# A change to a kernel

A Trainium2 kernel in Tile. Each change is traced through the code before it is run; then its result is given, and at the end why.

## The inputs

From the reference program:

~~~python
D_MODEL = 2048
BATCH = 1
SEQ = 512
DEPTH = 2
NORM_EPS = 1e-6
BLOCK = 128
LRU_WIDTH = 1024
LRU_BLOCKS = 8
LRU_BLOCK_DIM = LRU_WIDTH // LRU_BLOCKS
CONV_WIDTH = 4
LRU_C = 8.0
SWA_Q_HEADS = 16
SWA_KV_HEADS = 2
SWA_HEAD_DIM = 64
SWA_GROUP = SWA_Q_HEADS // SWA_KV_HEADS
SWA_WIDTH = SWA_Q_HEADS * SWA_HEAD_DIM
SWA_KV_WIDTH = SWA_KV_HEADS * SWA_HEAD_DIM
WINDOW = 128
EVEN_SPLITS = [LRU_WIDTH, LRU_WIDTH, SWA_WIDTH, SWA_KV_WIDTH, SWA_KV_WIDTH, SWA_WIDTH]
EVEN_IN = sum(EVEN_SPLITS)
EVEN_MIX = LRU_WIDTH + SWA_WIDTH
MLA_HEADS = 8
MLA_Q_RANK = 768
MLA_KV_RANK = 512
MLA_NOPE = 128
MLA_ROPE = 64
MLA_V = 128
MLA_WIDTH = MLA_HEADS * MLA_V
ROPE_THETA = 10000.0
DIFF_HEADS = 8
DIFF_QK = 64
DIFF_V = 2 * DIFF_QK
DIFF_QK_WIDTH = DIFF_HEADS * 2 * DIFF_QK
DIFF_WIDTH = DIFF_HEADS * DIFF_V
DIFF_LAYER_IDX = 1
DIFF_LAMBDA_INIT = 0.8 - 0.6 * math.exp(-0.3 * DIFF_LAYER_IDX)
ODD_IN = sum(ODD_SPLITS)
ODD_MIX = MLA_WIDTH + DIFF_WIDTH
~~~

The reference program's inputs, by name, type and shape:

~~~text
x: float32 [1, 512, 2048]
norm_gains: float32 [2, 2048]
final_norm_gain: float32 [2048]
l0_w_in: float32 [2048, 4352]
l0_conv_w: float32 [4, 1024]
l0_conv_b: float32 [1024]
l0_gate_x_w: float32 [8, 128, 128]
l0_gate_x_b: float32 [8, 128]
l0_gate_a_w: float32 [8, 128, 128]
l0_gate_a_b: float32 [8, 128]
l0_lru_lambda: float32 [1024]
l0_sinks: float32 [16]
l0_w_out: float32 [2048, 2048]
l1_w_in: float32 [2048, 6464]
l1_q_norm: float32 [768]
l1_w_uq: float32 [768, 1536]
l1_kv_norm: float32 [512]
l1_w_ukv: float32 [512, 2048]
l1_lambda_q1: float32 [64]
l1_lambda_k1: float32 [64]
l1_lambda_q2: float32 [64]
l1_lambda_k2: float32 [64]
l1_subln: float32 [128]
l1_w_out: float32 [2048, 2048]
~~~

## The kernel

This version passes the check below. Parts that the changes do not touch are left out, as marked.

~~~python
import math
from contextlib import ExitStack
import numpy as np
import concourse.bass as bass
from concourse import mybir
from concourse._compat import with_exitstack
F32 = mybir.dt.float32
F32R = mybir.dt.float32r
AF = mybir.ActivationFunctionType
ALU = mybir.AluOpType
AX = mybir.AxisListType
P = 128
S = 512
D = 2048
KT = D // P
NB = S // P
EPS = 1e-6
NEG = -1e30
LAMBDA_INIT = 0.8 - 0.6 * math.exp(-0.3)
NSLOT = 76
WARM = 9
DEBUG = False
XPAD = 128
C_G0, C_G1, C_GF = 0, 16, 32
C_CW = 48
C_CB = C_CW + 32
C_GXB = C_CB + 8
C_GAB = C_GXB + 8
C_LAM = C_GAB + 8
C_SINK = C_LAM + 8
C_QN = C_SINK + 16
C_KVN = C_QN + 6
C_SUB = C_KVN + 4
C_SGN = C_SUB + 1
C_DL = C_SGN + 1
NSM = C_DL + 256
class Engine:
    def __init__(self, plan, name, engine, cost):
        self.plan, self.name, self.engine, self.cost = plan, name, engine, cost
    def __getattr__(self, op):
        f = getattr(self.engine, op)
        def call(*args, **kw):
            aps = [a for a in list(args) + list(kw.values()) if hasattr(a, "tensor")]
            outs = [kw[k] for k in ("out", "accum_out") if k in kw]
            if "out" not in kw:
                outs.append(args[0])
            if op == "tensor_tensor_reduce":
                outs.append(args[-1])
            self.plan.note(self.name, self.cost(op, args, kw), outs, aps)
            return f(*args, **kw)
        return call
def _free(ap):
    n = 1
    for d in ap.shape[1:]:
        n *= d
    return n
class Plan:
    HOP = 0.25
    def __init__(self):
        self.now = 0.0
        self.free_at = {}
        self.ready = {}
        self.read = {}
        self.writer = {}
        self.tasks = []
        self.n = 0
        self.busy = False
        self.table = None
# ... lines 69 to 90 left out
    def pe_cost(self, op, args, kw):
        if op == "transpose":
            return 0.108
        rhs = args[2]
        n = _free(rhs)
        if rhs.dtype == F32R:
            return 0.003 + (n / 2400.0 if n >= 256 else 0.213)
        return 0.006 + max(n, 64) * 4 / 2400.0
    TABLES = {AF.Exp: "e", AF.Sigmoid: "s", AF.Sqrt: "q", AF.Silu: "u"}
    def act_cost(self, op, args, kw):
        c = 0.1 + _free(args[1]) / 1200.0
        if "accum_out" in kw:
            c += 0.09
        t = self.TABLES.get(args[2])
        if args[2] == AF.Tanh and self.table not in ("e", "s", "u"):
            t = "s"
        if t and t != self.table:
            self.table = t
            c += 1.3
        return c
    def dve_cost(self, op, args, kw):
        n = _free(args[1] if len(args) > 1 and hasattr(args[1], "shape") else args[0])
        if op == "reciprocal":
            return 0.1 + n * 6.25e-3
        if op in ("tensor_scalar", "tensor_copy", "memset"):
            return 0.13 + n * 0.52e-3
        return 0.08 + n * 1.04e-3
    def dma_cost(self, op, args, kw):
        if op == "dma_start":
            return _free(args[0]) * args[0].shape[0] * 4 / 355e3
        return 0.15
    def reuse(self, new, old):
        o = old.tensor.name
        self.read[new.tensor.name] = max(self.read.get(o, 0.0), self.ready.get(o, 0.0))
    def after(self, *aps):
        return max(self.ready.get(a.tensor.name, 0.0) for a in aps)
    def spawn(self, gen, at=0.0):
        self.n += 1
        self.tasks.append((at, self.n, gen))
    def _run(self, task):
        self.tasks.remove(task)
        try:
            t = next(task[2])
        except StopIteration:
            return
        self.tasks.append((t, task[1], task[2]))
    def tick(self):
        if self.busy:
            return
        self.busy = True
        while True:
            due = [t for t in self.tasks if t[0] <= self.now]
            if not due:
                break
            self._run(min(due, key=lambda t: t[:2]))
        self.busy = False
    def until(self, cond):
        while not cond():
            t = min(self.tasks, key=lambda t: t[:2])
            self.now = max(self.now, t[0])
            self._run(t)
@with_exitstack
def trunk_kernel(ctx: ExitStack, tc, xT, w0, w0o, wg, w1, w1u, wuq, wuk, wuv, w1o, small, cst, outT):
    plan = Plan()
# ... lines 155 to 160 left out
    after = plan.after
    cp = ctx.enter_context(tc.tile_pool(name="const", bufs=1))
    wp = ctx.enter_context(tc.tile_pool(name="wts", bufs=3))
    gp = ctx.enter_context(tc.tile_pool(name="gatew", bufs=2))
    bp = ctx.enter_context(tc.tile_pool(name="work", bufs=NSLOT))
    tp = ctx.enter_context(tc.tile_pool(name="tiny", bufs=24))
    ps = ctx.enter_context(tc.tile_pool(name="psum", bufs=2, space=bass.MemoryType.PSUM))
    dp = ctx.enter_context(tc.tile_pool(name="scratch", bufs=1, space=bass.MemoryType.DRAM))
    ET = mybir.EngineType
    ctx.enter_context(tc.manual_schedule(engines={ET.PE, ET.Activation, ET.DVE}))
    count = [0]
    def nm(s):
        count[0] += 1
        return f"{s}_{count[0]}"
    def wk(name, dt=F32):
        return bp.tile([P, S], dt, name=nm(name), tag="w")[:, :]
    def tiny(n, name="t", dt=F32):
        return tp.tile([P, n], dt, name=nm(name), tag="tiny" if dt == F32 else "tinyr")[:, :]
    def const(n, name, dt=F32):
        return cp.tile([P, n], dt, name=nm(name))[:, :]
    banks = {t: [0.0, 0.0] for t in ("mm", "o", "sc", "pt")}
    def bank(tag):
        t = min(banks[tag])
        banks[tag].remove(t)
        plan.now = max(plan.now, t)
        return ps.tile([P, S], F32, name=nm(tag), tag=tag, bufs=2)[:, :]
    def take(tag, out):
        while not banks[tag] or min(banks[tag]) > plan.now:
            yield max(plan.now + 0.2, min(banks[tag], default=0.0))
        out.append(bank(tag))
    def give(tag, t):
        banks[tag].append(max(plan.read[t.tensor.name], plan.ready[t.tensor.name]) + 0.1)
    def mm(out, lhsT, rhs, start, stop):
        pe.matmul(out, lhsT, rhs, start=start, stop=stop, skip_group_check=True)
    def transposes(out, in_, blocks):
        for b in blocks:
            c = slice(b * P, (b + 1) * P)
            pe.transpose(out[:, c], in_[:, c], ident)
    def high(dst, src):
        act.activation(dst, src, AF.Copy)
    def low(dst, src, h):
        dve.tensor_tensor(dst, src, h.bitcast(F32), ALU.subtract)
    def split(src, gain=None):
        h, l = wk("sh", F32R), wk("sl", F32R)
        if gain is None:
            high(h, src)
            low(l, src, h)
        else:
            act.activation(h, src, AF.Identity, scale=gain)
            dve.scalar_tensor_tensor(l, src, gain, h.bitcast(F32), ALU.mult, ALU.subtract)
        return h, l
    def mm3(out, wh, wl, x, start, stop):
        mm(out, wh, x[0], start, False)
        mm(out, wh, x[1], False, False)
        mm(out, wl, x[0], False, stop)
    pieces = []
    state = {"dma": 0, "split": 0}
    slots = {"wr": [], "wh": [], "wl": []}
    class Piece:
        ahead = 2
        def __init__(self, src, n, kept=False):
            self.src, self.n, self.kept = src, n, kept
            self.i = len(pieces)
            pieces.append(self)
        def slot(self, tag, dt):
            t = wp.tile([P, 1024], dt, name=nm(tag), tag=tag)[:, :]
            used = slots[tag]
            if len(used) >= 3:
                plan.reuse(t, used[-3])
            used.append(t)
            return t
        def load(self):
            self.raw = self.slot("wr", F32)
            sync.dma_start(self.raw[:, : self.n], self.src)
# ... lines 235 to 245 left out
        def want(self):
            last = len(pieces) - 1
            while state["split"] <= min(self.i + 2, last):
                while state["dma"] <= min(state["split"] + self.ahead, last):
                    pieces[state["dma"]].load()
                    state["dma"] += 1
                pieces[state["split"]].split()
                state["split"] += 1
        def get(self, off, n):
            h, l = self.parts[off // S]
            return h[:, off % S : off % S + n], l[:, off % S : off % S + n]
    class Sum(Piece):
        ahead = 3
        def __init__(self, srcs, others=(), into=0, wide=True):
            super().__init__(None, 1024)
            self.srcs, self.others, self.into, self.wide = srcs, others, into, wide
# ... lines 262 to 290 left out
    jobs = []
    class Job:
        def __init__(self, parts, X, done, pre=None, norm=None, tag="mm", block=None, half=None):
            self.parts, self.X, self.done, self.pre, self.norm = parts, X, done, pre, norm
            self.tag, self.block, self.half = tag, block, half
            self.acc = None
            jobs.append(self)
        def begin(self):
            if self.pre:
                self.pre()
            if self.acc is None:
                plan.until(lambda: banks[self.tag])
                self.acc = bank(self.tag)
# ... lines 304 to 319 left out
        def end(self):
            def finish():
                while self.norm is not None and self.norm.r is None:
                    yield plan.now + 0.3
                yield after(self.acc)
                keep = self.done(self.acc)
                if not keep:
                    give(self.tag, self.acc)
            plan.spawn(finish())
            plan.tick()
        def run(self):
            self.begin()
            for j in range(len(self.parts)):
                self.step(j)
            self.end()
    def run_pair(a, b, n):
        m = len(a.parts) - n
        for j in (a, b):
            j.begin()
            for i in range(m):
                j.step(i)
        for j in (a, b):
            for i in range(m, m + n):
                j.step(i)
            j.end()
    def big_parts(wt, m, kept=(False, False)):
        parts = []
        for hf in range(2):
            pc = Piece(wt[m, hf], 1024, kept[hf])
            parts += [(pc, j * P, hf * 8 + j) for j in range(8)]
        return parts
    def big_job(wt, m, X, done, pre=None, norm=None, kept=(False, False), tag="mm"):
        return Job(big_parts(wt, m, kept), X, done, pre, norm, tag)
    def column_rstd(parts, n, rc, cols):
# ... lines 354 to 383 left out
    class Norm:
        def __init__(self, n):
            self.acc, self.n, self.r = None, n, None
        def add(self, src):
            if self.acc is None:
                self.acc = wk("ss")
                act.activation(self.acc, src, AF.Square)
            else:
                sq = wk("sq")
                act.activation(sq, src, AF.Square)
                yield after(sq)
                dve.tensor_tensor(self.acc, self.acc, sq, ALU.add)
        def finish(self):
            self.col = const(NB, "rcol")
            yield from column_rstd([self.acc], self.n, self.col, range(NB))
            self.acc = None
            out = []
            yield from broadcast(self.col, NB, out)
            yield after(out[0])
            r = wk("rstd")
            act.activation(r, out[0], AF.Copy)
            give("pt", out[0])
            self.r = r
# ... lines 407 to 419 left out
    def col(c):
        return sm[:, c : c + 1]
# ... lines 422 to 431 left out
    def first_weights(m, q):
        raws[m, q] = wk("fr")
        sync.dma_start(raws[m, q], w0[m, q // 2][:, (q % 2) * S : (q % 2 + 1) * S])
    def load_x(k):
        xin[k] = wk("xin")
        sync.dma_start(xin[k], xT[k])
# ... lines 438 to 448 left out
    def square(k):
        yield from n0.add(xin[k])
        xin[k] = None
# ... lines 452 to 471 left out
    def parameters():
# ... lines 473 to 511 left out
        dve.tensor_scalar(sp4, sp4, 4.0, None, ALU.mult)
    def evac(acc, norm, name):
        z = wk(name)
        dve.tensor_tensor(z, acc, norm.r, ALU.mult)
        return z
    def stacks(z, out):
        yield after(z)
        a, b = wk("qa", F32R), wk("qb", F32R)
        high(a[0:64], z[0:64])
        high(b[64:128], z[64:128])
        yield after(a, b)
        low(a[64:128], z[0:64], a[0:64])
        low(b[0:64], z[64:128], b[64:128])
        out += [a, b]
    def stacked_scores(out, q, qs, kh, kl, ks):
        mm(out, q[:, qs], kh[:, ks], True, False)
        mm(out, q[:, qs], kl[:, ks], False, True)
# ... lines 529 to 567 left out
    hs, os_ = {}, {}
    def lru(t, xp, gw):
# ... lines 570 to 575 left out
        gh = gp.tile([P, 2 * P], F32R, name=nm("gh"), tag="gh", bufs=1)[:, :]
        gl = gp.tile([P, 2 * P], F32R, name=nm("gl"), tag="gl", bufs=1)[:, :]
# ... lines 578 to 586 left out
        for j, (dst, b) in enumerate(((gi, C_GXB), (th, C_GAB))):
# ... lines 588 to 608 left out
        hs[t] = h
    def swa(t, z):
# ... lines 611 to 658 left out
        def block(hh, n, cur):
            o = P if cur and n else 0
            return prs[hh][n // 2][:, n % 2, o : o + P]
# ... lines 662 to 673 left out
        def attend(j, ph, pl, outs):
            yield after(ph, pl)
            st = vs[g][:, j * P : (j + 1) * P]
            for o, c, n, begin in outs:
                mm(o, st, ph[:, c : c + n], begin, False)
                mm(o, st, pl[:, c : c + n], False, True)
# ... lines 680 to 701 left out
        A, B = slice(0, 64), slice(64, 128)
        for i, o in enumerate((o0, o1)):
            c = slice(256 * i, 256 * i + 256)
            act.activation(r[A, c], o[B, 0:256], AF.Copy)
            act.activation(r[B, c], o[A, 256:512], AF.Copy)
        yield after(r)
        for i, o in enumerate((o0, o1)):
            c = slice(256 * i, 256 * i + 256)
            dve.tensor_tensor(r[A, c], r[A, c], o[A, 0:256], ALU.add)
            dve.tensor_tensor(r[B, c], r[B, c], o[B, 256:512], ALU.add)
            give("o", o)
        os_[t] = r
    def gates0(t, za, zb):
        while t not in hs or t not in os_:
            yield plan.now + 0.5
        yield after(za, zb)
        act.activation(za, za, AF.Silu)
        act.activation(zb, zb, AF.Silu)
        yield after(za, hs[t])
        dve.tensor_tensor(za, hs[t], za, ALU.mult)
        yield after(zb, os_[t])
        dve.tensor_tensor(zb, os_[t], zb, ALU.mult)
        Y0[2 * t] = za
        Y0[2 * t + 1] = zb
        hs[t] = os_[t] = 0
    def layer0_jobs(t):
        def x_done(acc):
            xp = gp.tile([P, S + XPAD], F32, name=nm("xp"), tag="xp", bufs=1)[:, :]
            dve.memset(xp[:, 0:3], 0.0)
            dve.tensor_tensor(xp[:, 3 : 3 + S], acc, n0.r, ALU.mult)
            gw = gp.tile([P, 2 * P], F32, name=nm("gw"), tag="gw")[:, :]
            pool.dma_start(gw, wg[t])
            plan.spawn(lru(t, xp, gw))
        def q_done(acc):
            plan.spawn(swa(t, evac(acc, n0, "qz")))
        zs = []
        def g_done(acc):
            zs.append(evac(acc, n0, "gz"))
            if len(zs) == 2:
                plan.spawn(gates0(t, *zs))
        big_job(w0, 2 + 4 * t, X0, x_done, None, n0)
        big_job(w0, 4 + 4 * t, X0, q_done, None, n0)
        yield
        big_job(w0, 3 + 4 * t, X0, g_done, None, n0, tag="mm" if t else "pt")
        big_job(w0, 5 + 4 * t, X0, g_done, None, n0)
        yield
    plan.spawn(keys_values())
    plan.spawn(parameters())
    order = [layer0_jobs(t) for t in range(8)]
    for t in (0, 0, 1, 1, 2, 2, 3, 3, 4, 4, 5, 5, 6, 7, 6, 7):
        next(order[t])
    class Output:
        def __init__(self, wt, Y, res, sink, count, held=0):
            self.Y, self.YS, self.res, self.xr = Y, [None] * 16, res, {}
            self.next, self.upto, self.gap = 0, 16, 0.0
            self.jobs = [big_job(wt, m, self.YS, self.done(m, sink), self.pre(m), None, (False, m < held))
                         for m in range(count)]
        def start(self, upto, gap):
            self.upto, self.gap = upto, gap
            plan.spawn(self.splitter())
        def splitter(self):
            while self.next < 16:
                k = self.next
                while k >= self.upto or self.Y[k] is None:
                    yield plan.now + 0.4
                yield after(self.Y[k])
                h, l = wk("yh", F32R), wk("yl", F32R)
                high(h, self.Y[k])
                yield after(h)
                low(l, self.Y[k], h)
                self.YS[k] = h, l
                self.Y[k] = None
                self.next = k + 1
                yield plan.now + self.gap
        def fetch(self, m):
            if m < 16 and m not in self.xr:
                self.xr[m] = wk("xr")
                pool.dma_start(self.xr[m], self.res[m])
        def pre(self, m):
            def f():
                if m == 0:
                    self.upto, self.gap = 16, 0.0
                self.fetch(m)
                self.fetch(m + 1)
            return f
        def done(self, m, sink):
            return lambda acc: sink(m, acc, self.xr.pop(m))
    x1d = dp.tile([16, P, S], F32, name="x1d")[:, :, :]
    X1 = [None] * 16
    n1 = Norm(D)
    def sink0(m, acc, xr):
        dve.tensor_tensor(xr, acc, xr, ALU.add)
        pool.dma_start(x1d[m], xr)
        def post():
            yield after(xr)
            h, l = wk("sh", F32R), wk("sl", F32R)
            act.activation(h, xr, AF.Identity, scale=col(C_G1 + m))
            yield after(h)
            dve.scalar_tensor_tensor(l, xr, col(C_G1 + m), h.bitcast(F32), ALU.mult, ALU.subtract)
            X1[m] = h, l
            yield from n1.add(xr)
            if m == 15:
                yield from n1.finish()
        plan.spawn(post())
    O0 = Output(w0o, Y0, xT, sink0, 16)
    jobs[jobs.index(O0.jobs[0]) - 1].pre = lambda: O0.start(8, 0.5)
    Y1 = [None] * 16
    def softmax_max(p, sc, n, negm, scale):
        nk = (n + 1) * P
        dve.tensor_tensor_reduce(p[:, :nk], sc[:, :nk], cmask[:, S - nk :], -scale, 3e38, ALU.add, ALU.min, negm)
    def softmax_exp(p, n, negm, sums):
        nk = (n + 1) * P
        act.activation(p[:, :nk], p[:, :nk], AF.Exp, scale=-1.0, bias=negm, accum_out=sums)
    def transposed(a, n, out):
        yield after(a)
        t = []
        yield from take("pt", t)
        transposes(t[0], a, range(n + 1))
        yield after(t[0])
        aT = wk("aT")
        act.activation(aT[:, : (n + 1) * P], t[0][:, : (n + 1) * P], AF.Copy)
        give("pt", t[0])
        yield after(aT)
        out.append(aT)
    def diff(h, st):
# ... lines 827 to 829 left out
        o = []
        yield from take("o", o)
        o = o[0]
        ssq = tiny(NB, "ssq")
        res = {}
        def scores(n):
            nk = (n + 1) * P
            w = max(nk, 256)
            negm, sums, pp = tiny(2, "negm"), tiny(2, "sums"), []
            for c in range(2):
                sc = []
                yield from take("sc", sc)
                sc = sc[0]
                stacked_scores(sc[:, :w], q[c], slice(n * P, (n + 1) * P), kt[c], klow[c], slice(0, w))
                p = wk("p")
                yield after(sc)
                softmax_max(p, sc, n, negm[:, c : c + 1], 0.125)
                give("sc", sc)
                yield after(p)
                softmax_exp(p, n, negm[:, c : c + 1], sums[:, c : c + 1])
                pp.append(p)
            res[n] = pp, sums
        yield from scores(0)
        for n in range(NB):
            (pp, sums), nk = res.pop(n), (n + 1) * P
            if n < NB - 1:
                yield from scores(n + 1)
            yield after(*pp)
# ... lines 858 to 869 left out
        yield after(ssq)
        dve.tensor_scalar(ssq, ssq, 1.0 / P, EPS, ALU.mult, ALU.add)
        yield after(ssq)
        pool.tensor_tensor(ssq, ssq, nhalf[:, 0:1].to_broadcast([P, NB]), ALU.pow)
        yield after(ssq) + 0.6
        osb = wk("osb")
        for n in range(NB):
            c = slice(n * P, (n + 1) * P)
            dve.scalar_tensor_tensor(osb[:, c], o[:, c], ssq[:, n : n + 1], gate[:, c], ALU.mult, ALU.mult)
        give("o", o)
        yield after(osb)
        t = []
        yield from take("pt", t)
        transposes(t[0], osb, range(NB))
        yield after(t[0])
        y = wk("y")
        act.activation(y, t[0], AF.Identity, scale=subs)
        give("pt", t[0])
        Y1[h] = y
    def diff_jobs(h):
        st = {}
        def fetch():
            for x, src in (("v", vd), ("g", gd)):
                st[x] = wk(x)
                pool.dma_start(st[x], src[h])
        def q_done(acc):
            z = evac(acc, n1, "dq")
            st["q"] = []
            plan.spawn(stacks(z, st["q"]))
        def k_done(acc):
            z = evac(acc, n1, "dk")
            lo = [wk("kl", F32R), wk("kl", F32R)]
            a = [wk("kh", F32R), wk("kh", F32R)]
            st["kh"], st["kl"] = a, lo
            def f():
                yield after(z)
                for c in range(2):
                    r, s = slice(64 * c, 64 * c + 64), slice(64 - 64 * c, 128 - 64 * c)
                    high(a[c][r], z[r])
                    high(a[c][s], z[r])
                    yield after(a[c])
                    low(lo[c][r], z[r], a[c][r])
                    low(lo[c][s], z[r], a[c][r])
                yield from diff(h, st)
            plan.spawn(f())
        big_job(w1, 2 * h, X1, q_done, fetch, n1)
        big_job(w1, 2 * h + 1, X1, k_done, None, n1)
    MG = [None] * 8
    mgd = dp.tile([8, P, S], F32, name="mgd")[:, :, :]
    vd = dp.tile([8, P, S], F32, name="vd")[:, :, :]
    gd = dp.tile([8, P, S], F32, name="gd")[:, :, :]
    def mla_gate_job(h, away):
        def done(acc):
            z = evac(acc, n1, "mg")
            def f():
                yield after(z)
                act.activation(z, z, AF.Silu)
                if away:
                    yield after(z)
                    pool.dma_start(mgd[h], z)
                else:
                    MG[h] = z
            plan.spawn(f())
        j = big_job(w1, 16 + h, X1, done, None, n1)
        if h == 0:
            j.pre = lambda: plan.spawn(differences())
    NT = 6
    TS = [None] * NT
    def differences():
        A, B = slice(0, 256), slice(256, 512)
        def fetch(k):
            xa, xb = wk("xa"), wk("xb")
            sync.dma_start(xa, x1d[k])
            sync.dma_start(xb, x1d[8 + k])
            return xa, xb
        nxt = fetch(0)
        for k in range(NT):
            xa, xb = nxt
            if k + 1 < NT:
                nxt = fetch(k + 1)
            yield after(xa, xb)
            act.activation(xa, xa, AF.Identity, scale=col(C_G1 + k))
            act.activation(xb, xb, AF.Identity, scale=col(C_G1 + 8 + k))
            yield after(xa, xb)
            t13, t42 = wk("ta"), wk("tb")
            dve.tensor_tensor(t13[:, A], xa[:, A], xa[:, B], ALU.subtract)
            dve.tensor_tensor(t42[:, A], xb[:, A], xb[:, B], ALU.subtract)
            dve.tensor_tensor(t13[:, B], xa[:, B], xb[:, B], ALU.subtract)
            dve.tensor_tensor(t42[:, A], t42[:, A], t13[:, A], ALU.subtract)
            dve.scalar_tensor_tensor(t42[:, B], t13[:, A], -1.0, xb[:, B], ALU.mult, ALU.subtract)
            yield after(t42)
            r = []
            for t in (t13, t42):
                h = wk("th", F32R)
                high(h, t)
                r.append(h)
            yield after(*r)
            for i, t in enumerate((t13, t42)):
                l = wk("tl", F32R)
                low(l, t, r[i])
                r[i] = r[i], l
            TS[k] = r
    class Unit:
        def __init__(self, wt, sink):
            self.wt, self.sink, self.pre = wt, sink, None
            W = lambda m, kh, i: wt[m, kh, i]
            n = NT // 2
            seq = []
            self.keep = []
            for i in range(n):
                p1 = Sum([W(0, 0, i)])
                p5 = Sum([W(1, 0, i), W(1, 1, i)], wide=False)
                p6 = Sum([], (p5, p1), None)
                self.keep.append(p6)
                seq += [(p1, "X", "B11", i), (p5, "Y", "T1", i), (p6, "Z", "T2", i)]
            seq.append(self.first)
            for i in range(n):
                seq.append((Sum([W(0, 0, i), W(1, 0, i)], (), 1), "X", "T3", i))
                if i < 2:
                    if i == 0:
                        seq.append(self.second)
                    seq.append((Piece(W(0, i, 3), 1024), "ZY", None, i))
            seq.append(self.third)
            for i in range(n):
                p2 = Sum([W(0, 1, i)])
                p3 = Sum([], (self.keep[i], p2), 0)
                seq += [(p2, "Z", "B21", i), (p3, "Y", "B22", i)]
            seq.append(self.fourth)
            for i in range(n):
                seq.append((Sum([W(1, 1, i)], (), 0, i % 2 == 0), "X", "T4", i))
            seq.append(self.fifth)
            for i in range(2):
                seq.append((Piece(W(1, i, 3), 1024), "XZ", None, i))
            self.seq = seq
            jobs.append(self)
# ... lines 1005 to 1050 left out
        def order(self):
            return ("mm", "o", "sc")
        def steps(self, name, *ops):
            def f():
                for b in range(2):
                    for op in ops:
                        yield from op(b)
                self.done.add(name)
            plan.spawn(f())
        def wait(self, *names):
            plan.until(lambda: all(x in self.done for x in names))
        def combine(self, out, x, y, op, sign=ALU.add):
            def f(b):
                p, q = self.banks[x][b], self.vals[y][b]
                yield after(p, q)
                r = q if op else wk(out)
                dve.tensor_tensor(r, p, q, sign)
                self.vals[out][b] = r
            return f
        def leave(self, out, m, tokens):
            def f(b):
                z = self.vals[out][b]
                plan.spawn(self.sink(m, 2 * tokens + b, z))
                yield plan.now
            return f
        def free(self, x):
            def f(b):
                give(self.tags[x], self.banks[x][b])
                yield plan.now
            return f
        def first(self):
            def copy(b):
                p = self.banks["X"][b]
                yield after(p)
                self.vals["s1"][b] = wk("s1")
                act.activation(self.vals["s1"][b], p, AF.Copy)
            self.steps("s1", copy)
            self.wait("s1")
            self.begun -= {("X", 0), ("X", 1)}
            self.steps("s3", self.combine("s2", "Z", "s1", False), self.combine("s3", "Y", "s2", False))
        def second(self):
            self.wait("s3")
            self.begun -= {("Z", 0), ("Z", 1), ("Y", 0), ("Y", 1)}
        def third(self):
            self.steps("t", self.combine("t", "X", "s3", False, ALU.subtract))
        def fourth(self):
            self.wait("t")
            self.steps("top", self.combine("c11", "Z", "s1", True), self.leave("c11", 0, 0),
                       self.combine("c12", "Y", "s3", True), self.leave("c12", 0, 1), self.free("Y"))
        def fifth(self):
            self.wait("top")
            self.begun -= {("Z", 0), ("Z", 1)}
        def last(self):
            self.steps("end", self.combine("c21", "X", "s2", True, ALU.subtract), self.free("X"),
                       self.leave("c21", 1, 0), self.combine("c22", "Z", "t", True), self.free("Z"),
                       self.leave("c22", 1, 1))
    def away(dst, func):
        def sink(m, n, z):
            yield after(z)
            act.activation(z, z, func, scale=n1.col[:, n : n + 1])
            yield after(z)
            pool.dma_start(dst[4 * m : 4 * m + 4].rearrange("h p t -> p h t")[:, :, n * P : (n + 1) * P],
                           z.rearrange("p (h t) -> p h t", h=4))
        return sink
    for h in range(5):
        mla_gate_job(h, True)
    Unit(w1u[0], away(vd, AF.Identity))
    Unit(w1u[1], away(gd, AF.Silu))
    for h in range(8):
        diff_jobs(h)
    class Latent:
        def __init__(self, base, n, gcol):
            self.C, self.norm, self.n, self.seen = [None] * n, Norm(n * P), n, 0
            for j in range(n):
                big_job(w1, base + j, X1, self.done(j, gcol), None, n1)
        def done(self, j, gcol):
            def f(acc):
                z = evac(acc, n1, "cz")
                def g():
                    yield after(z)
                    h, l = wk("ch", F32R), wk("cl", F32R)
                    act.activation(h, z, AF.Identity, scale=col(gcol + j))
                    yield after(h)
                    dve.scalar_tensor_tensor(l, z, col(gcol + j), h.bitcast(F32), ALU.mult, ALU.subtract)
                    self.C[j] = h, l
                    yield from self.norm.add(z)
                    self.seen += 1
                    if self.seen == self.n:
                        yield from self.norm.finish()
                plan.spawn(g())
            return f
    KR = []
    def rope_key_done(acc):
        z = evac(acc, n1, "kr")
        def f():
            zs = wk("krs")
            yield after(z)
            for a, b in ((0, 32), (32, 0), (64, 96), (96, 64)):
                act.activation(zs[a : a + 32], z[b : b + 32], AF.Copy)
            yield after(zs)
            dve.scalar_tensor_tensor(zs, zs, col(C_SGN), sinT, ALU.mult, ALU.mult)
            dve.tensor_tensor(z, z, cosT, ALU.mult)
            dve.tensor_tensor(z, z, zs, ALU.add)
            yield after(z)
            h, l = wk("krh", F32R), wk("krl", F32R)
            high(h, z)
            yield after(h)
            low(l, z, h)
            KR.extend((h, l))
        plan.spawn(f())
    LQ = Latent(29, 6, C_QN)
    LKV = Latent(25, 4, C_KVN)
    big_job(w1, 24, X1, rope_key_done, None, n1)
    for h in range(5, 8):
        mla_gate_job(h, False)
    qrs = {}
    VC = {}
    def value_jobs(g):
        pcs = [Piece(wuv[g, i], 1024, True) for i in range(2)]
        def done(n):
            def f(acc):
                v = wk("v")
                act.activation(v, acc, AF.Identity, scale=LKV.norm.col[:, n : n + 1])
                VC[g, n] = v
            return f
        for n in range(NB):
            Job([(pcs[k // 2], (k % 2) * S, k) for k in range(4)], LKV.C, done(n), None, LKV.norm, block=n)
    def rope_jobs(g):
        ab = []
        def done(acc):
            ab.append(evac(acc, LQ.norm, "ur"))
            if len(ab) == 2:
                plan.spawn(f(*ab))
        def f(a, b):
            ra, rb, t1, t2 = wk("ra"), wk("rb"), wk("rt"), wk("rt")
            yield after(a, b)
            for args in ((ra, a, cosT, ALU.mult), (t1, b, sinT, ALU.mult), (ra, ra, t1, ALU.subtract),
                         (rb, b, cosT, ALU.mult), (t2, a, sinT, ALU.mult), (rb, rb, t2, ALU.add)):
                dve.tensor_tensor(*args)
                yield plan.now + 0.8
            yield after(ra, rb)
            for i in range(2):
                z = wk("qr")
                for j in range(2):
                    r = 32 * (2 * i + j)
                    act.activation(z[64 * j : 64 * j + 32], ra[r : r + 32], AF.Copy)
                    yield plan.now + 0.7
                    act.activation(z[64 * j + 32 : 64 * j + 64], rb[r : r + 32], AF.Copy)
                    yield plan.now + 0.7
                s = []
                yield from stacks(z, s)
                qrs[4 * g + 2 * i], qrs[4 * g + 2 * i + 1] = s
        for i in range(2):
            pc = Piece(wuq[8 + 2 * g + i][:, :768], 768)
            Job([(pc, j * P, j) for j in range(6)], LQ.C, done, None, LQ.norm)
    started = [0]
    def mla(h, st):
        while h not in qrs or not KR or "q" not in st or "k" not in st or h != started[0] or (h // 4, NB - 1) not in VC:
            yield plan.now + 0.4
        q, k, qr = st["q"], st["k"], qrs.pop(h)
        st.clear()
        if MG[h] is None:
            MG[h] = wk("mg")
            pool.dma_start(MG[h], mgd[h])
        vc = slice((h % 4) * P, (h % 4 + 1) * P)
        v = [VC[h // 4, n] for n in range(NB)]
        o = []
        yield from take("o", o)
        started[0] += 1
        o = o[0]
        yield after(qr, *KR, *q, *k)
        res = {}
        def scores(n):
            w = max((n + 1) * P, 256)
            qs = slice(n * P, (n + 1) * P)
            sc = []
            yield from take("sc", sc)
            sc = sc[0]
            out = sc[:, :w]
            mm3(out, q[0][:, qs], q[1][:, qs], (k[0][:, :w], k[1][:, :w]), True, False)
            mm(out, qr[:, qs], KR[0][:, :w], False, False)
            mm(out, qr[:, qs], KR[1][:, :w], False, True)
            negm, sums, p = tiny(1, "negm"), tiny(1, "sums"), wk("p")
            yield after(sc)
            softmax_max(p, sc, n, negm, 192.0 ** -0.5)
            give("sc", sc)
            yield after(p)
            softmax_exp(p, n, negm, sums)
            res[n] = p, sums
        yield from scores(0)
        for n in range(NB):
            (p, sums), nk = res.pop(n), (n + 1) * P
            if n < NB - 1:
                yield from scores(n + 1)
            yield after(p)
# ... lines 1246 to 1251 left out
        yield after(o)
        dve.tensor_tensor(MG[h], o, MG[h], ALU.mult)
        give("o", o)
        Y1[8 + h] = MG[h]
    def mla_jobs(h):
        st = {}
        def part(key, norm, name):
            def done(acc):
                z = evac(acc, norm, name)
                def f():
                    yield after(z)
                    hi, lo = wk("mh", F32R), wk("ml", F32R)
                    high(hi, z)
                    yield after(hi)
                    low(lo, z, hi)
                    st[key] = hi, lo
                    if key == "k":
                        plan.spawn(mla(h, st))
                plan.spawn(f())
            return done
        pc = Piece(wuq[h][:, :768], 768)
        Job([(pc, j * P, j) for j in range(6)], LQ.C, part("q", LQ.norm, "qn"), None, LQ.norm)
        pc = Piece(wuk[h], S)
        Job([(pc, j * P, j) for j in range(4)], LKV.C, part("k", LKV.norm, "kn"), None, LKV.norm)
    heads = []
    for h in range(8):
        if h % 4 == 0:
            rope_jobs(h // 4)
            value_jobs(h // 4)
        heads.append(len(jobs))
        mla_jobs(h)
    X2 = [None] * 16
    n2 = Norm(D)
    TAIL = 3
    firsts = {}
    def sink1(m, acc, xr):
        dve.tensor_tensor(xr, acc, xr, ALU.add)
        X2[m] = xr
        def post():
            yield after(xr)
            yield from n2.add(xr)
        plan.spawn(post())
    O1 = Output(w1o, Y1, x1d, sink1, 16 - TAIL, 2)
    jobs[heads[5]].pre = lambda: O1.start(16, 1.5)
    def finish(half, parts):
        c = slice(256 * half, 256 * half + 256)
        rc = const(2, "rcf")
        yield from column_rstd(parts, D, rc, [2 * half, 2 * half + 1])
        out = []
        yield from broadcast(rc, 2, out)
        yield after(out[0])
        for i, (m0, n) in enumerate(((0, 4), (4, 4), (8, 4), (12, 2), (14, 2))):
            tag = "wr" if half == 0 or i < 3 else ("wh", "wl")[i - 3]
            st = wp.tile([P, 1024], F32, name=nm("st"), tag=tag)[:, :].rearrange("p (m t) -> p m t", m=4)
            for m in range(m0, m0 + n):
                if half == 1 and m < 15:
                    dve.tensor_tensor(st[:, m - m0], X2[m][:, c], out[0][:, :256], ALU.mult)
                else:
                    dve.scalar_tensor_tensor(st[:, m - m0], X2[m][:, c], col(C_GF + m), out[0][:, :256],
                                             ALU.mult, ALU.mult)
                yield plan.now + 0.4
            sync.dma_start(outT[m0 : m0 + n].rearrange("m p t -> p m t")[:, :, c], st[:, :n])
    def gain(m):
        x = X2[m][:, 256:512]
        act.activation(x, x, AF.Identity, scale=col(C_GF + m))
    def tail_done(m, half):
        c = slice(256 * half, 256 * half + 256)
        def f(acc):
            if half == 0:
                X2[m] = O1.xr.pop(m)
            x = X2[m][:, c]
            dve.tensor_tensor(x, acc[:, c], x, ALU.add)
            def post():
                yield after(x)
                sq = wk("sq")
                act.activation(sq[:, c], x, AF.Square)
                if half == 1:
                    for i in (range(13) if m == 13 else ()):
                        gain(i)
                        yield plan.now + 0.4
                    if m < 15:
                        gain(m)
                if m < 15:
                    yield after(sq)
                    dve.tensor_tensor(n2.acc[:, c], n2.acc[:, c], sq[:, c], ALU.add)
                else:
                    yield from finish(half, [n2.acc, sq])
            plan.spawn(post())
            return half == 0
        return f
    tails = []
    for i, m in enumerate(range(16 - TAIL, 16)):
        tails.append((m, big_parts(w1o, m, (m < 15, m < 15)), "mm" if i < 2 else "o"))
    def share(m, j):
        def f():
            j.acc = firsts[m].acc
        return f
    def fetch(m):
        def f():
            O1.fetch(m)
            O1.fetch(m + 1)
        return f
    for half in range(2):
        for m, parts, tag in tails:
            j = Job(parts, O1.YS, tail_done(m, half), None, tag=tag, half=half)
            j.pre = fetch(m) if half == 0 else share(m, j)
            firsts.setdefault(m, j)
    skip = None
    for i, j in enumerate(jobs):
        if j is O1.jobs[0]:
            run_pair(j, jobs[i + 1], 3)
            skip = jobs[i + 1]
        elif j is not skip:
            j.run()
        if DEBUG:
            print("job", i, "%.1f" % plan.now)
    plan.until(lambda: not plan.tasks)
def _ranges(*spans):
    return np.concatenate([np.arange(a, b) for a, b in spans])
def _tiles0():
    q, k, v, g = 2048, 3072, 3200, 3328
    out = [_ranges((k, k + 128)), _ranges((v, v + 128))]
    for t in range(8):
        out.append(_ranges((t * 128, t * 128 + 128)))
        out.append(_ranges((1024 + t * 128, 1024 + t * 128 + 128)))
        out.append(_ranges((q + t * 128, q + t * 128 + 128)))
        out.append(_ranges((g + t * 128, g + t * 128 + 128)))
    return out
def _tiles1():
    cq, ckv, kr, mg, dq, dk, dv, dg = 0, 768, 1280, 1344, 2368, 3392, 4416, 5440
    out = []
    for h in range(8):
        for b in (dq, dk):
            out.append(_ranges((b + 128 * h, b + 128 * h + 128)))
    for h in range(8):
        out.append(_ranges((mg + 128 * h, mg + 128 * h + 128)))
    out.append(_ranges((kr, kr + 64), (kr, kr + 64)))
    for j in range(4):
        out.append(_ranges((ckv + 128 * j, ckv + 128 * j + 128)))
    for j in range(6):
        out.append(_ranges((cq + 128 * j, cq + 128 * j + 128)))
    return out
def _pack(w, tiles, rows=None):
    if rows is not None:
        w = w[rows]
    out = np.empty((len(tiles), w.shape[0] // 1024, 128, 1024), w.dtype)
    for i, c in enumerate(tiles):
        p = w[:, c].reshape(-1, 8, 128, 128).transpose(0, 2, 1, 3)
        out[i] = p.reshape(p.shape[0], 128, 1024)
    return out
def _pack_quarters(w, cols):
    p = w[:, cols].reshape(2, -1, 2, 128, 2, 512).transpose(4, 0, 1, 3, 2, 5)
    return p.reshape(2, 2, -1, 128, 1024)
def _pack_small(w, cols):
    p = w[:, cols].reshape(-1, 128, len(cols)).transpose(1, 0, 2)
    return p.reshape(128, -1)
def _constants():
    i = np.arange(128)
    ident = np.eye(128, dtype=np.float32)
    ones = np.ones((128, 128), np.float32)
    rel = i[:, None] + 128 - np.arange(256)[None, :]
    smask = np.where((rel >= 0) & (rel < 128), np.float32(0), np.float32(NEG))
    cmask = np.zeros((128, 512), np.float32)
    cmask[:, 384:] = np.where(i[None, :] <= i[:, None], np.float32(0), np.float32(NEG))
    freq = np.float32(10000.0) ** (-np.arange(32, dtype=np.float32) / np.float32(32))
    ang = freq[:, None] * np.arange(512, dtype=np.float32)[None, :]
    cos = np.tile(np.cos(ang.astype(np.float64)).astype(np.float32), (4, 1))
    sin = np.tile(np.sin(ang.astype(np.float64)).astype(np.float32), (4, 1))
    sgn = np.tile(np.repeat(np.array([-1, 1], np.float32), 32), 2)
    return np.ascontiguousarray(np.concatenate([ident, ones, smask, cmask, cos, sin], 1)), sgn
def kernel(x, norm_gains, final_norm_gain,
           l0_w_in, l0_conv_w, l0_conv_b, l0_gate_x_w, l0_gate_x_b, l0_gate_a_w, l0_gate_a_b,
           l0_lru_lambda, l0_sinks, l0_w_out,
           l1_w_in, l1_q_norm, l1_w_uq, l1_kv_norm, l1_w_ukv,
           l1_lambda_q1, l1_lambda_k1, l1_lambda_q2, l1_lambda_k2, l1_subln, l1_w_out):
    import concourse.bacc as _bacc
    import concourse.tile as _tile
    from concourse.bass_utils import run_bass_kernel_spmd as _run
    A = np.asarray
    x = A(x)
    xT = np.ascontiguousarray(x[0].T).reshape(16, 128, 512)
    plain = [np.arange(128 * m, 128 * m + 128) for m in range(16)]
    w0 = _pack(A(l0_w_in), _tiles0())
    rows0 = np.concatenate([_ranges((128 * t, 128 * t + 128), (1024 + 128 * t, 1152 + 128 * t)) for t in range(8)])
    w0o = _pack(A(l0_w_out), plain, rows0)
    wg = np.ascontiguousarray(np.concatenate([A(l0_gate_x_w), A(l0_gate_a_w)], axis=2))
    w1 = _pack(A(l1_w_in), _tiles1())
    w1u = np.stack([_pack_quarters(A(l1_w_in), np.arange(c, c + 1024)) for c in (4416, 5440)])
    rows1 = np.concatenate([np.arange(1024, 2048), np.arange(1024)])
    w1o = _pack(A(l1_w_out), plain, rows1)
    uq = A(l1_w_uq)
    wuq = np.zeros((12, 128, 1024), uq.dtype)
    for h in range(8):
        wuq[h, :, :768] = _pack_small(uq, np.arange(192 * h, 192 * h + 128))
    for g in range(2):
        for i in range(2):
            cols = _ranges(*[(192 * h + 128 + 32 * i, 192 * h + 160 + 32 * i) for h in range(4 * g, 4 * g + 4)])
            wuq[8 + 2 * g + i, :, :768] = _pack_small(uq, cols)
    ukv = A(l1_w_ukv)
    wuk = np.stack([_pack_small(ukv, np.arange(256 * h, 256 * h + 128)) for h in range(8)])
    wuv = np.stack([
        _pack_small(ukv, _ranges(*[(256 * h + 128, 256 * h + 256) for h in range(4 * g, 4 * g + 4)]))
        .reshape(128, 2, 1024).transpose(1, 0, 2) for g in range(2)])
    cst, sgn = _constants()
    def cols(v):
        return A(v).reshape(-1, 128).T
    def rep(v):
        return np.broadcast_to(A(v)[None, :], (128, A(v).shape[0]))
    small = np.ascontiguousarray(np.concatenate([
# ... lines 1461 to 1464 left out
        rep(l1_lambda_q1), rep(l1_lambda_k1), rep(l1_lambda_q2), rep(l1_lambda_k2)], axis=1))
    arrays = {"xT": xT, "w0": w0, "w0o": w0o, "wg": wg, "w1": w1, "w1u": w1u, "wuq": wuq, "wuk": wuk, "wuv": wuv, "w1o": w1o,
              "small": small, "cst": cst}
    arrays = {k: np.ascontiguousarray(v) for k, v in arrays.items()}
    nc = _bacc.Bacc("TRN2", target_bir_lowering=False, num_devices=1)
    args = [nc.dram_tensor("in_" + k, v.shape, mybir.dt.from_np(v.dtype), kind="ExternalInput").ap()
            for k, v in arrays.items()]
    out = nc.dram_tensor("outT", (16, 128, 512), F32, kind="ExternalOutput").ap()
# ... lines 1473 to 1478 left out
~~~

## The check

Each version is built for the chip and then run in the instruction-level simulator with its race detector on. The run must end, and the outputs must be finite and agree with the reference within bounds. A version can fail by a data race, a semaphore race, a deadlock, NaN or inf, wrong values, a read of memory that it has not written, or a refusal by the build. The simulator fills memory that was never written with NaN and refuses most reads of bytes that still belong to an earlier tile. Tile gives a tile its slot at its first write; tiles of one tag take their slots in the order in which the code first writes them, while other ready work may be reordered; a deadlock over slots is found when the kernel is built. The race detector takes semaphore waits and drains, with what follows from them, as order. Queue order serves between TensorE's matmuls and transposes, except in the row-tile case below; on another engine it does not order a compute instruction's write after an earlier compute instruction's read, whatever the distance. It also counts as data races, when nothing orders them, two engines on one PSUM bank and 32-partition quadrant, reads included; two matmuls from different row tiles of one tiling mode into one bank and quadrant; and two Pool instructions in which different Q7 cores both read or both write the same 16 partitions, the cores being counted from each operand's start partition. A wait on an engine's compute instruction covers its earlier compute instructions. Most reads of SBUF or PSUM bytes last written under another tensor's name are refused, padding included.

## Change 1, to the kernel above

~~~diff
--- before.py
+++ after.py
@@ -886,38 +886,48 @@
         act.activation(y, t[0], AF.Identity, scale=subs)
         give("pt", t[0])
         Y1[h] = y
-    def diff_jobs(h):
-        st = {}
-        def fetch():
-            for x, src in (("v", vd), ("g", gd)):
+    qd, kd, vd, gd = (dp.tile([8, P, S], F32, name=x)[:, :, :] for x in ("qd", "kd", "vd", "gd"))
+    def diff_heads(hs):
+        def fetch(h):
+            st = {}
+            for x, src in (("q", qd), ("k", kd), ("v", vd), ("g", gd)):
                 st[x] = wk(x)
                 pool.dma_start(st[x], src[h])
-        def q_done(acc):
-            z = evac(acc, n1, "dq")
+            return st
+        def features_first(z, out):
+            yield after(z)
+            t = []
+            yield from take("pt", t)
+            transposes(t[0], z, range(NB))
+            yield after(t[0])
+            out.append(t[0])
+        nxt = fetch(hs[0])
+        for i, h in enumerate(hs):
+            st = nxt
+            t = []
+            yield from features_first(st["q"], t)
             st["q"] = []
-            plan.spawn(stacks(z, st["q"]))
-        def k_done(acc):
-            z = evac(acc, n1, "dk")
+            yield from stacks(t[0], st["q"])
+            give("pt", t.pop())
+            yield from features_first(st["k"], t)
+            z = t.pop()
             lo = [wk("kl", F32R), wk("kl", F32R)]
             a = [wk("kh", F32R), wk("kh", F32R)]
+            for c in range(2):
+                r, s = slice(64 * c, 64 * c + 64), slice(64 - 64 * c, 128 - 64 * c)
+                high(a[c][r], z[r])
+                high(a[c][s], z[r])
+                yield after(a[c])
+                low(lo[c][r], z[r], a[c][r])
+                low(lo[c][s], z[r], a[c][r])
+                yield plan.now
+            give("pt", z)
             st["kh"], st["kl"] = a, lo
-            def f():
-                yield after(z)
-                for c in range(2):
-                    r, s = slice(64 * c, 64 * c + 64), slice(64 - 64 * c, 128 - 64 * c)
-                    high(a[c][r], z[r])
-                    high(a[c][s], z[r])
-                    yield after(a[c])
-                    low(lo[c][r], z[r], a[c][r])
-                    low(lo[c][s], z[r], a[c][r])
-                yield from diff(h, st)
-            plan.spawn(f())
-        big_job(w1, 2 * h, X1, q_done, fetch, n1)
-        big_job(w1, 2 * h + 1, X1, k_done, None, n1)
+            if i + 1 < len(hs):
+                nxt = fetch(hs[i + 1])
+            yield from diff(h, st)
     MG = [None] * 8
     mgd = dp.tile([8, P, S], F32, name="mgd")[:, :, :]
-    vd = dp.tile([8, P, S], F32, name="vd")[:, :, :]
-    gd = dp.tile([8, P, S], F32, name="gd")[:, :, :]
     def mla_gate_job(h, away):
         def done(acc):
             z = evac(acc, n1, "mg")
@@ -930,7 +940,7 @@
                 else:
                     MG[h] = z
             plan.spawn(f())
-        j = big_job(w1, 16 + h, X1, done, None, n1)
+        j = big_job(w1, h, X1, done, None, n1)
         if h == 0:
             j.pre = lambda: plan.spawn(differences())
     NT = 6
@@ -1114,10 +1124,9 @@
         return sink
     for h in range(5):
         mla_gate_job(h, True)
-    Unit(w1u[0], away(vd, AF.Identity))
-    Unit(w1u[1], away(gd, AF.Silu))
-    for h in range(8):
-        diff_jobs(h)
+    for i, (dst, func) in enumerate(((qd, AF.Identity), (kd, AF.Identity), (vd, AF.Identity), (gd, AF.Silu))):
+        Unit(w1u[i], away(dst, func))
+    first_filler = len(jobs)
     class Latent:
         def __init__(self, base, n, gcol):
             self.C, self.norm, self.n, self.seen = [None] * n, Norm(n * P), n, 0
@@ -1158,11 +1167,15 @@
             low(l, z, h)
             KR.extend((h, l))
         plan.spawn(f())
-    LQ = Latent(29, 6, C_QN)
-    LKV = Latent(25, 4, C_KVN)
-    big_job(w1, 24, X1, rope_key_done, None, n1)
+    LQ = Latent(13, 6, C_QN)
+    LKV = Latent(9, 4, C_KVN)
+    big_job(w1, 8, X1, rope_key_done, None, n1)
     for h in range(5, 8):
         mla_gate_job(h, False)
+    def heads_start():
+        for i in range(2):
+            plan.spawn(diff_heads(range(i, 8, 2)), plan.now + 8 * i)
+    jobs[first_filler].pre = heads_start
     qrs = {}
     VC = {}
     def value_jobs(g):
@@ -1378,11 +1391,8 @@
         out.append(_ranges((g + t * 128, g + t * 128 + 128)))
     return out
 def _tiles1():
-    cq, ckv, kr, mg, dq, dk, dv, dg = 0, 768, 1280, 1344, 2368, 3392, 4416, 5440
+    cq, ckv, kr, mg = 0, 768, 1280, 1344
     out = []
-    for h in range(8):
-        for b in (dq, dk):
-            out.append(_ranges((b + 128 * h, b + 128 * h + 128)))
     for h in range(8):
         out.append(_ranges((mg + 128 * h, mg + 128 * h + 128)))
     out.append(_ranges((kr, kr + 64), (kr, kr + 64)))
@@ -1436,7 +1446,7 @@
     w0o = _pack(A(l0_w_out), plain, rows0)
     wg = np.ascontiguousarray(np.concatenate([A(l0_gate_x_w), A(l0_gate_a_w)], axis=2))
     w1 = _pack(A(l1_w_in), _tiles1())
-    w1u = np.stack([_pack_quarters(A(l1_w_in), np.arange(c, c + 1024)) for c in (4416, 5440)])
+    w1u = np.stack([_pack_quarters(A(l1_w_in), np.arange(c, c + 1024)) for c in (2368, 3392, 4416, 5440)])
     rows1 = np.concatenate([np.arange(1024, 2048), np.arange(1024)])
     w1o = _pack(A(l1_w_out), plain, rows1)
     uq = A(l1_w_uq)
~~~

### Trace

1. The hunks, in diff order.
 - `diff_jobs` becomes the generator `diff_heads(hs)`. It touches new DRAM tiles `qd`, `kd`, tag "w" slots, the two "pt" banks, and "o"/"sc" through `diff`.
 - The old `vd`, `gd` definitions are dropped, since the new line makes all four.
 - `mla_gate_job` indexes `w1` at `h` instead of `16 + h`.
 - Four `Unit`s replace two, and eight `diff_jobs` pairs go.
 - Latent bases change to 13 and 9, and the rope key job's index to 8. `heads_start` is hung on `jobs[first_filler].pre`.
 - `_tiles1` loses 16 tiles.
 - `w1u` gains column starts 2368 and 3392.

2. Weight indices. `_tiles1` now emits mg at 0..7, kr at 8, ckv at 9..12 and cq at 13..18. The uses are `big_job(w1, h,...)` for 0..7, `big_job(w1, 8,...)`, `Latent(9, 4,...)` for 9..12 and `Latent(13, 6,...)` for 13..18. First, middle and last agree, and no access runs past 19 tiles.

3. Unit order. `w1u` stacks 2368 (dq), 3392 (dk), 4416 (dv), 5440 (dg). The loop pairs them with `qd, kd, vd, gd`. Each range is 1024 columns, eight heads of 128. Silu goes only to `gd`, as before.

4. Layout of `qd`. The `away` sink holds z as [128 tokens, 4 heads x 128 features], scaled by `n1.col[:, n : n + 1]`, and writes `dst[4*m : 4*m+4]` at columns n*128. So `qd[h]` has token-in-block on partitions and (block n, feature) on columns. `diff` needs features on partitions. `features_first` runs `transposes(t[0], z, range(NB))`: for b=0 columns 0:128 become [feature, token 0..127], and for b=3 columns 384:512 become tokens 384..511. The result is [128 features, 512 tokens], the form `evac` used to give, with the rstd already applied. No factor is lost or doubled.

5. Who writes the scratch before the first read? The leaves are c11 (m=0, n=0,1), c12 (m=0, n=2,3), c21 and c22 (m=1). Heads 0..3 need m=0 only. `fifth` waits for "top", then two more "XZ" pieces follow, and the first filler's `pre` fires after that. The first fetches are heads 0 and 1. Could `gd[4]` be read before its write is emitted? Head 4 is fetched when head 2 is about to enter `diff`, a whole head later, while the "end" sinks take a few microseconds of plan time. `qd`, `kd` and `vd` were finished by earlier Units. DRAM tiles are tracked, so an emitted write is waited for.

6. Do the four `dp.tile` calls from one expression share a slot in a bufs=1 pool? `const` calls `cp.tile([P, n], dt, name=nm(name))` repeatedly from one line in a bufs=1 pool, and those tiles live together. Distinct names therefore give distinct slots there, and the four names here differ, so these likely do not share either.

7. Operands. `stacks` now gets z in PSUM. `high(a[0:64], z[0:64])` is a ScalarE read of PSUM into SBUF, which is legal. `low(a[64:128], z[0:64], a[0:64])` is a VectorE op with one PSUM input and one SBUF input. The Trainium skill's PSUM page forbids only a second PSUM tensor input. The k path has the same form, `low(lo[c][s], z[r], a[c][r])`. GpSimd and DMA never see z. The transpose takes F32 SBUF input and writes F32 PSUM, 512 columns, which is one bank.

8. Bank conflict. In the k loop c=0 has VectorE reading z[0:64] while c=1 has ScalarE reading z[64:128]. The quadrants are disjoint (0,1 against 2,3). The PSUM page of the Trainium skill says different quadrants of one bank do not collide. The framework also orders different-engine accesses of one tensor's bank. In `stacks`, the low of z[0:64] reads what the high wrote, and the high/low pairs on the same rows are ordered by that dependence on `a` or `b`.

9. "pt" accounting. q: take, `stacks`, then `give("pt", t.pop())`; the list is empty again before k's `features_first`. k: `z = t.pop()` and later `give("pt", z)`. `diff` takes and gives one at a time. With two heads, each holds at most one of two banks, and while it holds one only time yields occur, no second take. Norm broadcasts can wait but always get a bank later. `plan.read` has an entry for each bank, because `high` and `low` went through the wrapped engines.

10. "o" and "sc". Two `diff`s hold both "o" banks. `mla` also takes "o", but a `diff` needs only "sc" and "pt" to finish, and those are released inside each use. The Unit's "o" banks are freed by `fourth` and its "sc" banks by `last`, and `take` waits for that. No cycle of holders appears.

11. Tag "w" slots, 76. Question: do two heads plus prefetch exceed them? During the fillers X1 takes 32. LQ.C grows to 12, LKV.C to 8, KR to 2 and MG to 3. Each head in flight holds 2 q stacks, 4 k tiles, v, the gate, up to 4 p tiles and transients, roughly 11 to 15, plus 4 prefetched. Around the end of LQ this reads 32+12+a few+two heads near 15, which is 75 to 85. The old order reached about 68 with Latents and Y1, plus the tail of a head. TS (24) is dead once the last Unit ends.

12. That sum is not tight enough to decide. `diff`'s v handling and Unit's steps are left out, and head duration against the filler's roughly 145 µs sets the overlap. If heads finish early, X1+C+Y1 stays near 68. The stagger `8 * i` suggests short heads. The slot risk stays open; it would be a build-time deadlock.

13. Precision. q and k now go through the add/subtract combination, whose operands are still split in high and low F32R parts. Scores get slightly more rounding than before, with nothing printed that loses low parts.

14. `heads_start` attaches to LQ's first job, whose `pre` is None, so nothing is overwritten. `mla_gate_job(0)` keeps its `differences` hook. `spawn(gen, at)` accepts the offset.

15. Weighing. Layout, indices, operands, banks and DRAM order all close. The riskiest new access is the two-engine PSUM reading of z by `high` and `low`, closed by the framework's ordering of different-engine accesses of one tensor's bank. What remains possible is slot exhaustion with two heads beside X1 and the latents, which the printed lines do not establish. The forecast is a pass, with deadlock as the main alternative.

Verdict before the run: it passes the check (chance of passing: 66 in 100).

### Result

The version deadlocked.

~~~text
DeadlockException: Deadlock detected!
Tile wr_1740_9046 (needed by I-9047, InstDMACopy from kernel.py::50) is waiting for a slot of tag 'wr' of pool 'wts' (bufs=3); all of that tag's slots are held by wr_1673_8806, wr_1689_8876, wr_1718_8963.
Tile sq_1709_8932 (needed by I-8933, InstActivation from kernel.py::50) is waiting for a slot of tag 'w' of pool 'work' (bufs=76); all of that tag's slots are held by ch_1514_8166, ch_1551_8305, ch_1590_8435, ch_1624_8601, ch_1660_8765, ch_1701_8916, cl_1515_8167, cl_1552_8306, cl_1591_8436, cl_1625_8602, cl_1661_8766, cl_1702_8917, cz_1692_8885, g_1499_8119, g_1536_8250, g_1646_8710, g_1687_8867, k_1644_8706, k_1685_8863, kh_1638_8671, kh_1639_8672, kh_1681_8832, kh_1682_8833, kl_1636_8669, kl_1637_8670, kl_1679_8830, kl_1680_8831, p_1672_8800, p_1678_8826, p_1698_8897, q_1643_8704, q_1684_88 [cut]
Tile sc_1712_8945 (needed by I-8946, InstMatmult from kernel.py::50) is waiting for a slot of tag 'sc' of pool 'psum' (bufs=2); all of that tag's slots are held by sc_1703_8920, sc_1707_8927.
If the tiles on a line above must be live at the same time, raise bufs= for their tag or give some of them another tag.
  line 1483, in kernel: with _tile.TileContext(nc) as tc:
~~~

## Trying a fix

Steps 11 and 12: at the last square of `LQ`, `sq_1709` finds all 76 "w" slots held, among them twelve `ch`/`cl` and four `g` from two active and two prefetched heads; the list is cut. Heads need bounding before both latents accumulate beside `X1`.

~~~diff
--- before.py
+++ after.py
@@ -902,7 +902,6 @@
             yield after(t[0])
             out.append(t[0])
-        nxt = fetch(hs[0])
-        for i, h in enumerate(hs):
-            st = nxt
+        for h in hs:
+            st = fetch(h)
             t = []
             yield from features_first(st["q"], t)
@@ -924,6 +923,4 @@
             give("pt", z)
             st["kh"], st["kl"] = a, lo
-            if i + 1 < len(hs):
-                nxt = fetch(hs[i + 1])
             yield from diff(h, st)
     MG = [None] * 8
@@ -1168,9 +1165,11 @@
             KR.extend((h, l))
         plan.spawn(f())
+    for h in range(5, 8):
+        mla_gate_job(h, True)
+    LKV = Latent(9, 4, C_KVN)
+    heads_end = len(jobs)
     LQ = Latent(13, 6, C_QN)
-    LKV = Latent(9, 4, C_KVN)
+    jobs[heads_end].pre = lambda: plan.until(lambda: all(y is not None for y in Y1[:8]))
     big_job(w1, 8, X1, rope_key_done, None, n1)
-    for h in range(5, 8):
-        mla_gate_job(h, False)
     def heads_start():
         for i in range(2):
~~~

Beside two heads, `X1` (32), `LKV.C` (8), two rstd tiles and up to six finished `y` make 48. Without prefetch a head likely needs at most 13, so about 74 of 76. `LQ` starts after all heads, near 67. Gates 5 to 7 go through `mgd`, which `mla` already fetches. The risks are hidden tiles in the left-out part of `diff`, and a second fault behind the deadlock; the count makes a pass likelier than not. Chance of passing: 73 in 100.

The patched version passed the check.

The run confirms that every slot request is met within the 76; it was not made on a chip. The patch cures the fault by bounding what is live. The 13 slots per head rest on left-out lines of `diff` and were not measured. The 67 counts `LQ.C` as filled, with a few transients; at the start of `LQ` the named tiles and eight `y` make 50. The patch gives up the prefetch and the overlap of the heads with `LQ` and the rope key job. The prefetch, the reordered jobs and the wait were not run singly.

## Why change 1 failed

The rule is the one stated under the check: a tile needs a slot at its first write, and tiles of one tag are first written in the order of the code. `Norm.add` writes its square through ScalarE, which is in `manual_schedule`. The inside of `manual_schedule` is not printed; if it keeps ScalarE in the order of the code, later activations, among them those that would let `p` and other tiles go, stay behind it, and the waits for `sc` and `wr` likely follow.

Before the change the head jobs came ahead of `LQ` and `LKV` in the list of jobs; after it, `heads_start` runs at the first job of `LQ`, so `LQ.C` fills beside two heads and their prefetch.

On a chip. The build stops while the instructions are being ordered, so no program exists and nothing reaches a chip.

The trace in hindsight. Step 12 went wrong. Step 11 had reached the place, "75 to 85" against 76. Step 12 left the risk open, but leaned on "If heads finish early" and "The stagger `8 * i` suggests short heads". An offset of start times says nothing of a head's length.

Listing the tiles would have settled more. `X1` stays live because every filler job up to `mla_gate_job(7, False)` reads it. `LQ.C` must wait for `rope_jobs` and `mla_jobs`. The prefetch stands before `yield from diff(h, st)`, so it is held through the whole of `diff`. The patched version shortens just such overlaps, and passes.

Step 10's "a `diff` needs only "sc" and "pt" to finish" is false, since a `diff` also needs tag "w" slots. It looked for a cycle only among PSUM holders, and never asked what a blocked `sq` does to the ScalarE order. Step 15 named slot exhaustion as what remained possible, and forecast a pass all the same. The layout and index steps 2 to 4 hold.

To carry over. When a change moves long-lived work beside other long-lived work, list every live tile of the shared tag at the overlap, prefetched ones included. A total that can pass `bufs` makes a first write wait, and it is a deadlock when every release that could serve it stands behind that write.
